# A change to a kernel

A Trainium2 kernel in raw Bass for eight cores. Each change is traced through the code before it is run; then its result is given, and at the end why.

## The inputs

From the reference program:

~~~python
D_MODEL = 1024
BATCH = 1
SEQ = 1024
DEPTH = 2
N_MIXERS = 2
N_FNET = (DEPTH + 1) // 2
N_RWKV = DEPTH // 2
FNET_GROUPS = 4
FNET_GROUP_DIM = D_MODEL // FNET_GROUPS
HEAD_DIM = 64
N_HEADS = D_MODEL // HEAD_DIM
N_DIR = 2
R_DECAY = max(32, int(round(1.8 * D_MODEL ** 0.5 / 32)) * 32)
R_AAA = max(32, int(round(1.8 * D_MODEL ** 0.5 / 32)) * 32)
R_GATE = max(32, int(round(0.6 * D_MODEL ** 0.8 / 32)) * 32)
D_FF = 256 * ((8 * D_MODEL // 3 + 255) // 256)
CONV_WIDTH = 3
RMS_EPS = 1e-6
GN_EPS = 64e-5
L2_EPS = 1e-12
kernel_name = 'hybrid_fnet_rwkv7_encoder'
_drawn_inputs = setup_inputs
def setup_inputs(seed: int = 0) -> dict:
    key = jax.random.key(seed)
    ks = iter(jax.random.split(key, 32))
    nrm = lambda shape, scale: jax.random.normal(next(ks), shape, jnp.float32) * scale
    uni = lambda shape, lo, hi: jax.random.uniform(next(ks), shape, jnp.float32, lo, hi)
    d = D_MODEL
    return {
        'x': nrm((BATCH, SEQ, d), 1.0),
        'norm_mix_g': 1.0 + nrm((DEPTH, d), 0.05),
        'norm_ffn_g': 1.0 + nrm((DEPTH, d), 0.05),
        'norm_final_g': 1.0 + nrm((d,), 0.05),
        'fnet_w_o': nrm((N_FNET, d, d), d ** -0.5),
        'fnet_b_o': nrm((N_FNET, d), 0.01),
        'rwkv_mu': uni((N_RWKV, 2, 6, d), 0.0, 0.5),
        'rwkv_w_rkv': nrm((N_RWKV, 3, d, d), d ** -0.5),
        'rwkv_w0': uni((N_RWKV, N_DIR, d), -6.0, -1.0),
        'rwkv_w1': nrm((N_RWKV, N_DIR, d, R_DECAY), d ** -0.5),
        'rwkv_w2': nrm((N_RWKV, N_DIR, R_DECAY, d), 0.1 * R_DECAY ** -0.5),
        'rwkv_a0': nrm((N_RWKV, N_DIR, d), 0.1),
        'rwkv_a1': nrm((N_RWKV, N_DIR, d, R_AAA), d ** -0.5),
        'rwkv_a2': nrm((N_RWKV, N_DIR, R_AAA, d), R_AAA ** -0.5),
        'rwkv_g1': nrm((N_RWKV, d, R_GATE), d ** -0.5),
        'rwkv_g2': nrm((N_RWKV, R_GATE, d), R_GATE ** -0.5),
        'rwkv_k_k': 0.85 + nrm((N_RWKV, d), 0.05),
        'rwkv_k_a': 1.0 + nrm((N_RWKV, d), 0.05),
        'rwkv_r_k': nrm((N_RWKV, N_HEADS, HEAD_DIM), 0.1),
        'rwkv_ln_w': 1.0 + nrm((N_RWKV, d), 0.05),
        'rwkv_ln_b': nrm((N_RWKV, d), 0.01),
        'rwkv_w_o': nrm((N_RWKV, d, d), d ** -0.5),
        'ffn_w_in': nrm((DEPTH, d, 2 * D_FF), d ** -0.5),
        'ffn_conv_w': nrm((DEPTH, CONV_WIDTH, 2 * D_FF), CONV_WIDTH ** -0.5),
        'ffn_conv_b': nrm((DEPTH, 2 * D_FF), 0.01),
        'ffn_w_out': nrm((DEPTH, D_FF, d), D_FF ** -0.5),
    }
def setup_inputs(seed=0):
    import zlib
    import numpy as np
    out = dict(_drawn_inputs(seed))
    spreads = {}
    factors = {'fnet_b_o': 4.031,
     'rwkv_w1': 8.0,
     'rwkv_w2': 8.0,
     'rwkv_a0': 3.952,
     'rwkv_ln_w': 2.882,
     'rwkv_ln_b': 21.933,
     'ffn_conv_b': 5.827}
    for name, (base, spread) in spreads.items():
        noise = np.random.default_rng([zlib.crc32(name.encode()), seed]).standard_normal(out[name].shape)
        drawn = base * np.exp(spread * noise) if base else spread * noise
        out[name] = jnp.asarray(drawn.astype(out[name].dtype))
    for name, factor in factors.items():
        out[name] = (out[name] * factor).astype(out[name].dtype)
    return out
~~~

## The kernel

This version passes the check below. Parts that the changes do not touch are left out, as marked.

~~~python
from contextlib import ExitStack
import numpy as np
import concourse.bass as bass
from concourse import mybir
F32 = mybir.dt.float32
F32R = mybir.dt.float32r
I32 = mybir.dt.int32
ALU = mybir.AluOpType
ACT = mybir.ActivationFunctionType
AX = mybir.AxisListType
P = 128
D = 1024
S = 1024
KT = D // P
HALF = 512
GROUPS = 4
# ... lines 17 to 22 left out
HD = 64
NZ = 2
CH = 64
NCH = S // CH
# ... lines 27 to 52 left out
    def sb(self, name, shape, dt=F32):
        return self.stack.enter_context(self.nc.sbuf_tensor(f"{self.stage}_{name}", shape, dt))
    def ps(self, name, shape, dt=F32):
# ... lines 56 to 58 left out
def after(eng, sem, count):
    if not (isinstance(count, int) and count <= 0):
        eng.wait_ge(sem, count)
# ... lines 62 to 68 left out
    for dst, src in ahead:
        sp.dma_start(dst, src).then_inc(done, 16)
    sp.wait_ge(done, 16 * len(ahead))
def identity(pool, idn, done, count):
    pool.memset(idn[:, :], 0.0).then_inc(done, 1)
    pool.wait_ge(done, count + 1)
    pool.affine_select(out=idn[:, :], in_=idn[:, :], compare_op=ALU.not_equal, fill=1.0, base=0, pattern=[[-1, P]],
                       channel_multiplier=1).then_inc(done, 1)
# ... lines 77 to 94 left out
def fnet(nc, sems, io, h, x_hi, x_lo, rstd, ahead):
# ... lines 96 to 107 left out
    te, to = ([h[:, 2 * u + i, :].rearrange("p (g d) -> p g d", g=GROUPS) for u in range(2)] for i in range(2))
# ... lines 109 to 116 left out
    with Buffers(nc, "fn", sems) as b:
# ... lines 118 to 140 left out
        ps = b.ps("ps", [P, 8, HALF])
# ... lines 142 to 156 left out
        with nc.Block() as block:
# ... lines 158 to 221 left out
            def _(act):
# ... lines 223 to 260 left out
                def spread(n):
                    u = n % 2
                    act.wait_ge(s["wf"], 2 * n + 2)
                    after(act, s["pe_n"], n - 1)
                    act.copy(w_hi[u], wf[u]).then_inc(s["w_hi"], 1)
# ... lines 266 to 418 left out
            def _(pe):
# ... lines 420 to 478 left out
                small = ps[:, 7, 0:2 * GROUPS].rearrange("p (g n) -> p g n", g=GROUPS)
# ... lines 480 to 483 left out
                small = ps[:, 7, 2 * GROUPS:2 * GROUPS + 2]
# ... lines 485 to 832 left out
def mix_project(nc, sems, old_sems, put_sems, io, scr, fetch, kall, h, rstd, w_hi, w_lo, w, gain, mu, pick, spare):
# ... lines 834 to 840 left out
    with Buffers(nc, "mp", sems) as b:
# ... lines 842 to 854 left out
        ps = b.ps("ps", [P, 8, HALF])
# ... lines 856 to 899 left out
        left, turns, stored = {}, {}, {}
# ... lines 901 to 1136 left out
OWN = CH * 2
BLOCKS = S // OWN
NPOS = NCH - OWN // CH
# ... lines 1140 to 1142 left out
def states(nc, sems, old_sems, put_sems, io, scr, fetch, keys, first, k_o, hn_o, wide_h, v_o, hid_o, r_o, g_o, early_tile, pc_o,
           edge):
    NB, LEN = CH // 16, NPOS * CH
    NTB = LEN // P
    BP = 2 * NB * NPOS
    HL, HH = slice(0, HD), slice(HD, P)
    half = (HL, HH)
    NPAIR = NPOS // 2
# ... lines 1151 to 1164 left out
    with Buffers(nc, "st", sems) as b:
# ... lines 1166 to 1169 left out
        kk, sq, inv, sg, ag, ep = (once[:, int(bounds[n]):int(bounds[n + 1])] for n in range(6))
# ... lines 1171 to 1195 left out
        LF, DI = ([early_tile[:, n * LEN:(n + 1) * LEN].rearrange("p (n t) -> p n t", t=CH), b.sb(f"{name}1", [P, NPOS, CH])]
# ... lines 1197 to 1202 left out
        M, Y2, Y0 = (mid_[:, n * LEN:(n + 1) * LEN].rearrange("p (n t) -> p n t", t=CH) for n in range(3))
        BT = b.sb("BT", [P, NPOS, HD])
        sub, tri, prod = (b.sb(n, [BP, 16, 16]) for n in ("sub", "tri", "prod"))
# ... lines 1206 to 1223 left out
        pm = b.ps("pm", [P, 2, 8, CH])
# ... lines 1225 to 1277 left out
        MEM_FIRST, MEM_DONE = 7, 33
# ... lines 1279 to 1316 left out
        with nc.Block() as block:
            @block.sync
            def _(sp):
# ... lines 1320 to 1326 left out
                def load_receptance(n):
# ... lines 1328 to 1331 left out
                    for tile_, dst, k, c in pieces(n):
                        src = io["w_rkv"][0, k.start * P:k.stop * P, tile_ * P + c.start:tile_ * P + c.stop]
                        sp.dma_start(dst, src.rearrange("(k p) n -> p k n", p=P)).then_inc(s_w0[tile_], 16)
                def send_blocks(t):
                    q = t % 2
                    sp.wait_ge(s["gd"], taken["L", t, 1][1])
                    for hh in range(2):
                        for k in range(NB):
                            p0 = HD * hh + 16 * k
# ... lines 1341 to 1346 left out
                def return_blocks(t):
# ... lines 1348 to 1353 left out
                    for hh in range(2):
                        for k in range(NB):
                            p0 = HD * hh + 16 * k
# ... lines 1357 to 1387 left out
            def _(pool):
                done = [0]
                def ordered(make):
                    after(pool, s["mem"], done[0])
                    make().then_inc(s["mem"], 1)
                    done[0] += 1
# ... lines 1394 to 1398 left out
                ordered(lambda: pool.affine_select(out=idn[:, :], in_=idn[:, :], compare_op=ALU.not_equal, fill=1.0, base=0,
                                                   pattern=[[-1, P]], channel_multiplier=1))
# ... lines 1401 to 1408 left out
                ordered(lambda: pool.affine_select(out=tri[:, :, :], in_=tri[:, :, :], compare_op=ALU.not_equal, fill=1.0,
                                                   base=0, pattern=[[-1, 16], [1, 16]], channel_multiplier=0))
                for hh in range(2):
                    eye = one[half[hh], hh, :]
                    ordered(lambda eye=eye: pool.affine_select(out=eye, in_=eye, compare_op=ALU.not_equal, fill=1.0, base=0,
                                                               pattern=[[-1, HD]], channel_multiplier=1))
                    up, lw = upper[half[hh], :], lower[half[hh], :]
                    of = off[half[hh], :].rearrange("p (a b) -> p a b", b=16)
                    ordered(lambda up=up: pool.affine_select(out=up, in_=up, compare_op=ALU.is_ge, fill=0.0, base=-1,
                                                             pattern=[[1, CH]], channel_multiplier=-1))
                    ordered(lambda lw=lw: pool.affine_select(out=lw, in_=lw, compare_op=ALU.is_ge, fill=0.0, base=-1,
                                                             pattern=[[-1, CH]], channel_multiplier=1))
                    ordered(lambda of=of: pool.affine_select(out=of, in_=of, compare_op=ALU.is_ge, fill=0.0, base=-1,
                                                             pattern=[[16, NB], [0, 16]], channel_multiplier=-1))
# ... lines 1423 to 1427 left out
                ordered(lambda: pool.affine_select(out=flip[:, :], in_=flip[:, :], compare_op=ALU.not_equal, fill=1.0, base=1 - P,
                                                   pattern=[[1, P]], channel_multiplier=1))
# ... lines 1430 to 1443 left out
                def values(t):
# ... lines 1445 to 1449 left out
                    src = scr["vrow"][0:LEN, t * P:(t + 1) * P].rearrange("(n s) (h i) -> s n h i", s=CH, h=2)
# ... lines 1451 to 1488 left out
            def _(act):
# ... lines 1490 to 1526 left out
                def own_hidden():
                    act.wait_ge(s["flip"], 1)
                    for g in range(2):
                        act.copy(v_back[:, g * HALF:(g + 1) * HALF],
                                 pm[:, g, :, :].rearrange("p c t -> p (c t)")).then_inc(s["vr"], 1)
# ... lines 1532 to 1562 left out
                def own_keys():
                    act.wait_ge(s_own_key, 16 * EDGE)
                    tail = kg[:, EDGE - 1, :].rearrange("p (k t) -> p k t", t=CH)
                    for dst, k0, k1 in ((k_o, 0, KT), (hid_o, KT, KT + 2)):
                        for c, src in edges(kg, 1, k0, k1):
                            act.copy(dst[:, :, c], src).then_inc(s["own"], 1)
                        act.copy(dst[:, :, WIN - 1:WIN], tail[:, k0:k1, CH - 1:CH]).then_inc(s["own"], 1)
                def body(i, early, mid, late, linked):
                    t = i + 2
                    def steps(*places):
                        for n in places if linked else ():
                            carry(i - 1, n)
                            if i == KT and n == 12:
                                act.wait_ge(s["gate"], 1)
                                for dst, src in taken_out(g_o, g_bank):
                                    act.copy(dst, src).then_inc(s["end"], 1)
                    if i == -1:
                        act.wait_ge(s["mem"], MEM_DONE)
# ... lines 1581 to 1607 left out
                    if early:
                        act.wait_ge(s["dve"], V_N * t + V_NORM)
                        after(act, s["dve"], V_N * (t - 1) + V_K)
                        act.copy(inv[:, :].rearrange("p (k h d) -> p k h d", h=2, d=HD),
                                 norm[:, :, :].unsqueeze(3).to_broadcast([P, NTB, 2, HD])).then_inc(s["act"], 1)
# ... lines 1613 to 1656 left out
            def _(dve):
# ... lines 1658 to 1669 left out
                dve.wait_ge(s["mem"], MEM_FIRST)
# ... lines 1671 to 1675 left out
                def take(kind, t, g):
                    at = place[kind, t, g]
                    dve.wait_ge(s["gram"], at + 1)
                    src = pg[:, at % 2, 0:NPAIR, :]
                    if kind == "L":
                        after(dve, s["merge"], M_N * (t - 2) + m_place["M", 1] + 1)
                        dve.tensor_tensor(pairs(LF[t % 2][:, :, :])[:, :, g, :], src,
                                          upper[:, :].unsqueeze(1).to_broadcast([P, NPAIR, CH]), ALU.mult).then_inc(s["gd"], 1)
                    else:
                        after(dve, s["merge"], M_N * t)
                        dve.tensor_tensor(slots(AR)[:, :, 1 + g, :], src,
                                          lower[:, :].unsqueeze(1).to_broadcast([P, NPAIR, CH]), ALU.mult).then_inc(s["gd"], 1)
                def substitute(t, rows):
                    if 1 in rows:
                        dve.wait_ge(s["rd"], 16 * t + 16)
                        after(dve, s["iw"], 16 * t)
                    for r in rows:
                        after(dve, s["sub"], 30 * t + 2 * (r - 1))
                        dve.tensor_tensor(prod[:, 0:r, 0:r], tri[:, 0:r, 0:r].rearrange("p s j -> p j s"),
                                          sub[:, 0:r, r:r + 1].rearrange("p s o -> p o s").to_broadcast([BP, r, r]),
                                          ALU.mult).then_inc(s["sub"], 1)
                        dve.wait_ge(s["sub"], 30 * t + 2 * r - 1)
                        dve.tensor_reduce(tri[:, r, 0:r], prod[:, 0:r, 0:r], AX.X, ALU.add).then_inc(s["sub"], 1)
                    if 15 in rows:
                        dve.wait_ge(s["sub"], 30 * t + 30)
                        dve.sem_inc(s["inv"], 1)
                def add(kind, dst, i, g):
                    at = m_place[kind, g]
                    dve.wait_ge(s["merge"], M_N * i + at + 1)
                    dve.tensor_tensor(dst[:, UNITS[g], :], pm[:, at % 2, 0:size(UNITS[g]), :], Y0[:, UNITS[g], :],
                                      ALU.add).then_inc(s["md"], 1)
                def operator(i, n):
                    g, odd = n // 2, n % 2
                    at = m_place["O", n]
                    dve.wait_ge(s["merge"], M_N * i + at + 1)
                    after(dve, s["link"], NPOS * (i - 1))
                    shape = [P, size(PAIRED[g]), 2, HD]
                    dve.tensor_tensor(ops[i % 2][:, odd::2, :, :][:, PAIRED[g]], pairs(pm[:, at % 2, 0:size(UNITS[g]), :]),
                                      one[:, :, :].unsqueeze(1).to_broadcast(shape), ALU.add).then_inc(s["md"], 1)
# ... lines 1715 to 1753 left out
                def own_inputs():
# ... lines 1755 to 1759 left out
                    for c, src in edges(hg, 2, 0, KT):
                        dve.tensor_copy(wide_h[:, :, c], src).then_inc(s["wide"], 1)
# ... lines 1762 to 1797 left out
                def own_bk(z):
# ... lines 1799 to 1801 left out
                    dve.wait_ge(s["merge"], M_N * (KT - 1))
# ... lines 1803 to 1820 left out
                def own_bonus():
# ... lines 1822 to 1826 left out
                    dve.wait_ge(s["we"], NZ)
# ... lines 1828 to 1845 left out
                def body(i, early, mid, late, linked):
# ... lines 1847 to 1850 left out
                    if i == -1:
                        dve.wait_ge(s["mem"], MEM_DONE)
# ... lines 1853 to 1896 left out
            def _(pe):
                pe.wait_ge(s["mem"], MEM_FIRST)
# ... lines 1899 to 1910 left out
                def within(kind, t, g):
# ... lines 1912 to 1925 left out
                    mm.then_inc(s["gram"], 1)
                def merge(t, *kinds):
                    lf, di, x = LF[t % 2], DI[t % 2], abk[t % 2]
                    factors = {"M": (lf, di), "Y0": (di, BT), "Y1": (M, Y0), "Y2": (M, Y1), "Y3": (M, Y2)}
                    needs = {"M": (), "Y0": (), "Y1": ("M", "Y0"), "Y2": ("Y1",), "Y3": ("Y2",), "O": ("Y3",)}
                    for at, (kind, g) in enumerate(merges):
                        if kind not in kinds:
                            continue
                        gg = g // 2 if kind == "O" else g
                        sem, value = m_taken[merges[at - 2]]
                        after(pe, s[sem], per_tile[sem] * (t if at >= 2 else t - 1) + value if at >= 2 or t else 0)
                        for need in needs[kind]:
                            sem, value = m_taken[need, gg]
                            pe.wait_ge(s[sem], per_tile[sem] * t + value)
                        if kind == "M":
                            pe.wait_ge(s["f"], t + 1)
                            pe.wait_ge(s["ir"], 128 * t + 128)
                        if kind == "Y0":
                            pe.wait_ge(s["ga"], taken["B", t, 1][1])
                        if kind == "O":
                            pe.wait_ge(s["gd"], taken["R", t, 1][1])
                        for n in range(size(UNITS[gg])):
                            j = UNITS[gg].start + n
                            if kind == "O":
                                h = half[g % 2]
                                for a in range(2):
                                    pe.matmul(pm[half[a], at % 2, n, :], AR[h, j, a, :], Y3[h, j, :], start=n == 0, stop=False)
                                continue
                            for h in half:
                                mm = pe.matmul(pm[h, at % 2, n, :], factors[kind][0][h, j, :], factors[kind][1][h, j, :],
                                               start=True, stop=True)
                        for j in range(UNITS[gg].start, UNITS[gg].stop) if kind == "O" else ():
                            hh, c = j % 2, j - j % 2 + g % 2
                            mm = pe.matmul(pm[half[1 - hh], at % 2, j - UNITS[gg].start, :], x[:, 2, c, :], one[:, hh, :], start=False,
                                           stop=j + 2 >= UNITS[gg].stop)
                        mm.then_inc(s["merge"], 1)
# ... lines 1962 to 1978 left out
                def own_hidden():
                    pe.wait_ge(s["v"], 3)
                    pe.wait_ge(s["mem"], MEM_DONE)
# ... lines 1982 to 2003 left out
                def own_norm():
                    pe.wait_ge(s["mem"], MEM_DONE)
# ... lines 2006 to 2048 left out
                def body(i, early, mid, late, linked):
                    t = i + 2
                    left = iter(range(NPOS))
# ... lines 2052 to 2143 left out
def own_output(nc, sems, io, y_o, before, last, edge, bonus, g_o, h_o, h2, n2, ahead):
    (ask, step_in, br, kv) = edge
    HL, HH = slice(0, HD), slice(HD, P)
    with Buffers(nc, "oo", sems) as b:
# ... lines 2148 to 2158 left out
        pm = b.ps("pm", [P, KT, 256])
# ... lines 2160 to 2177 left out
        with nc.Block() as block:
# ... lines 2179 to 2222 left out
            def _(act):
# ... lines 2224 to 2227 left out
                act.activation(sd[:, :, :], pm[:, :, 0:WIN], ACT.Sqrt, bias=eps[:, 0:1]).then_inc(s_a, 1)
# ... lines 2229 to 2267 left out
def own_feed_forward(nc, sems, io, out, out_stored, h2, n2, w, wo, c, gain):
    RW = FF_RING
    in_view = io["ffn_in"][1].rearrange("(k p) n -> p k n", p=P)
    with Buffers(nc, "of", sems) as b:
# ... lines 2272 to 2296 left out
        with nc.Block() as block:
# ... lines 2298 to 2311 left out
            def _(pool):
# ... lines 2313 to 2315 left out
                pool.affine_select(out=idn[:, :], in_=idn[:, :], compare_op=ALU.not_equal, fill=1.0, base=0,
                                   pattern=[[-1, P]], channel_multiplier=1).then_inc(s_mem, 1)
# ... lines 2318 to 2349 left out
            def _(act):
                def spread(i):
                    after(act, s_wo[i % RW], 16 * (i // RW))
                    after(act, s_dn, i - 1)
                    act.copy(wo_hi[i % 2][:, :, :], wo[i % RW][:, :, :]).then_inc(s_whi, 1)
# ... lines 2355 to 2411 left out
                    f = slice(hf * HALF, (hf + 1) * HALF)
                    dve.scalar_tensor_tensor(y[:, f], dn[:, hf, :], stat[:, 2:3], gain[:, f], ALU.mult, ALU.mult).then_inc(s_n, 1)
                dve.wait_ge(s_n, 3)
                dve.sem_inc(s_n, 1)
def recurrence(nc, sems, old_sems, scr, pc, first, St, spare, G, BK, ask, y_o, before):
    NP = NZ * KT
    NCH = OWN // CH
    NB = CH // 16
    G, BK = ([t[:, n] for n in range(OWN // CH)] for t in (G, BK))
    with Buffers(nc, "wkv", sems) as b:
        SV = [b.sb(f"SV{i}", [P, NP, 2, HD]) for i in range(2)]
# ... lines 2423 to 2437 stand in the diff
        off = b.sb("off", [P, CH])
        pg = b.ps("pg", [P, 2, 4, P])
        pm = b.ps("pm", [P, 2, 8, CH])
        pq = b.ps("pq", [P, 2, 8, CH])
# ... lines 2442 to 2456 stand in the diff
                def load(n, q):
                    after(sp, s["pe_x"], 2 * n - 2)
                    after(sp, s["pe_y"], 2 * n - 2)
                    after(sp, s["pe_s"], 2 * n - 2)
                    after(sp, s["tr"], 4 * n - 4)
                    for hh in range(2):
# ... lines 2463 to 2496 stand in the diff
                def ordered(make):
                    after(pool, s["mem"], done[0])
                    make().then_inc(s["mem"], 1)
                    done[0] += 1
                ordered(lambda: pool.memset(mask[:, :, :], 1.0))
                for hh in range(2):
                    for f in range(2):
                        mk = mask[HD * hh:HD * hh + HD, f, :]
                        ordered(lambda mk=mk, f=f: pool.affine_select(
                            out=mk, in_=mk, compare_op=ALU.is_ge, fill=0.0, base=f - 1, pattern=[[1, CH]],
                            channel_multiplier=-1))
# ... lines 2508 to 2524 stand in the diff
                        ordered(lambda hh=hh, q=q: pool.memset(LR[q][other[hh], :, 1 + hh, :], 0.0))
                pool.wait_ge(s["mem"], MEM_DONE)
                for n in range(NCH):
                    q = n % 2
                    pool.wait_ge(s[f"vt{q}"], 64 * (n // 2) + 64)
                    for hh in range(2):
                        after(pool, s["vc"], 2 * n + hh)
                        pool.tensor_copy(UV[q][other[hh], :, hh, :], SV[q][other[hh], :, hh, :]).then_inc(s["vc"], 1)
                pool.wait_ge(s["vc"], 2 * NCH)
                for n in range(NCH):
                    pool.wait_ge(s["tri"], 16 * n + 16)
                    after(pool, s["f"], n)
                    after(pool, s["pe_m"], 2 * n)
                    pool.tensor_tensor(F[:, :, :], LR[n % 2][:, :, 0, :], off[:, :].unsqueeze(1).to_broadcast([P, NP, CH]),
# ... lines 2539 to 2541 left out
            def _(pe):
                def gram(n, q):
                    for u in range(4):
                        bank = pairs_of_banks[u % 2]
                        after(pe, s["tri"], 16 * n + 4 * u - 4)
                        for k in range(4):
                            for hh in range(2):
                                mm = pe.matmul(bank[hh][:, k * P:(k + 1) * P], BK[q][half[hh], 4 * u + k, :, :],
                                               G[q][half[hh], 4 * u + k, hh, :, :], start=True, stop=True)
                                if k == 3:
                                    mm.then_inc(s["gram"], 1)
                def turn(n, q):
                    for u, bank in enumerate((py, pm)):
                        after(pe, s["bt"], 4 * n + 2 * u - 2)
                        for k in range(8):
                            for hh in range(2):
                                mm = pe.transpose(bank[:, hh, k, :],
                                                  BK[q][half[hh], 8 * u + k, :, :].rearrange("p f t -> p (f t)"),
                                                  idn[half[hh], half[hh]])
                                if k == 7:
                                    mm.then_inc(s["tr"], 1)
                def small(out, lhs, rhs):
                    for k in range(8):
                        for hh in range(2):
# ... lines 2566 to 2576 stand in the diff
                    after(pe, s["sv"], 4 * n)
                    pe.wait_ge(s["in"], 3)
                    for g in range(2):
                        after(pe, s["sum"], 2 * n + g - 1)
                        for k in range(8):
                            for hh in range(2):
                                j = 8 * g + k
# ... lines 2584 to 2598 stand in the diff
                            for hh in range(2):
                                j = 8 * g + k
                                mm = pe.matmul(pq[half[hh], g, k, :], BT[q][:, j, hh, :], UV[q][:, j, hh, :],
                                               start=True, stop=True)
                        mm.then_inc(s["pe_s"], 1)
                    for g in range(2):
                        after(pe, s["y"], 2 * n + g - 1)
                        pe.wait_ge(s["bt"], 4 * NCH)
                        for k in range(8):
                            j = 8 * g + k
                            for hh in range(2):
                                pe.matmul(py[half[hh], g, k, :], SV[q][:, j, hh, :], G[q][:, j, hh, 1, :], start=True,
                                          stop=False)
                            for hh in range(2):
                                mm = pe.matmul(py[half[hh], g, k, :], UV[q][:, j, hh, :], LR[q][:, j, 1 + hh, :],
                                               start=False, stop=True)
                        mm.then_inc(s["pe_y"], 1)
                for n in range(NCH):
                    gram(n, n % 2)
                    pe.wait_ge(s["mem"], MEM_IDN)
                    turn(n, n % 2)
                pe.wait_ge(s["tri"], 16 * NCH)
                for j in range(NP):
                    for h in half:
                        mm = pe.matmul(pg[h, 0, 0, j:j + 1], first[h, j, :], ask[h, j // KT, j % KT:j % KT + 1], start=True,
# ... lines 2624 to 2631 stand in the diff
                def turned(n, q):
                    for g in range(4):
                        hh, j0 = g % 2, 8 * (g // 2)
                        act.wait_ge(s["tr"], 4 * n + g + 1)
                        after(act, s["pe_s"], 2 * n - 2)
                        act.copy(BT[q][:, j0:j0 + 8, hh, :], (py, pm)[g // 2][:, hh, :, :]).then_inc(s["bt"], 1)
                def merged(n):
# ... lines 2639 to 2646 stand in the diff
                        act.wait_ge(s["pe_x"], 2 * n + g + 1)
                        act.copy(X[:, gs, :], pq[:, g, :, :]).then_inc(s["x"], 1)
# ... lines 2649 to 2656 stand in the diff
                        after(act, s["pe_y"], 2 * n)
                        for hh in range(2):
                            act.copy(SV[1 - q][half[hh], gs, hh, :], St[half[hh], gs, :]).then_inc(s["sv"], 1)
                    for g in range(2):
                        gs = slice(8 * g, 8 * g + 8)
                        act.wait_ge(s["pe_y"], 2 * n + g + 1)
                        act.copy(y_o[:, n, gs, :], py[:, g, :, :]).then_inc(s["y"], 1)
                for hh in range(2):
# ... lines 2665 to 2674 stand in the diff
                def triangles(n, q, some):
                    for g in some:
                        hh, j0 = g % 2, 4 * (g // 2)
                        dve.wait_ge(s["gram"], 8 * n + g + 1)
                        bank = pairs_of_banks[g // 2 % 2][hh]
                        for part, dst in ((other[hh], G[q][other[hh], j0:j0 + 4, hh, :, :]),
                                          (half[hh], LR[q][half[hh], j0:j0 + 4, 0:2 + hh:1 + hh, :])):
                            mk = mask[part, :, :].unsqueeze(1).to_broadcast([HD, 4, 2, CH])
                            dve.tensor_tensor(dst, bank[part, :].rearrange("p (j f t) -> p j f t", f=2, t=CH), mk,
# ... lines 2684 to 2706 stand in the diff
                        after(dve, s["st"], 2 * n + g - 1)
                        dve.tensor_tensor(sum_[:, gs, :], pq[:, g, :, :], St[:, gs, :], ALU.add).then_inc(s["sum"], 1)
                        dve.wait_ge(s["sum"], 2 * n + g + 1)
                        after(dve, s["sv"], 4 * n)
                        decay = pc[:, bass.ds(n, 1), gs].rearrange("p c j -> p (c j)").unsqueeze(2).to_broadcast([P, 8, HD])
                        dve.tensor_tensor(St[:, gs, :], sum_[:, gs, :], decay, ALU.mult).then_inc(s["st"], 1)
# ... lines 2713 to 2727 stand in the diff
    "fnet_gain": (P, D), "fnet_fold": (D, D), "fnet_nyq": (P, D), "fnet_b": (P, KT),
    "mix_gain": (P, KT), "ffn_gain": (2, P, KT), "final_gain": (P, D),
    "mu": (6, P, KT, 2), "w_rkv": (3, D, D), "w1": (D, NZ * RANK), "w2": (NZ * RANK, D),
    "a1": (D, NZ * RANK), "a2": (NZ * RANK, D), "g1": (D, RG), "g2": (RG, D), "vec": (P, 7, KT), "bias": (P, D),
    "ln": (P, 2, KT), "w_o": (D, D), "ffn_in": (2, D, 2 * DFF), "ffn_out": (2, DFF, D), "ffn_conv": (2, P, 2 * FT, 4),
    "turned": (P, S), "dirs": (P, NPOS * CH), "rows": (P, NPOS * CH), "go_on": (P, NPOS), "pick": (P, BLOCKS),
    "place": (P, 2 * S // P), "gather": (P, G_VALUE + 1), "inside": (P, WIN),
}
WHOLE = ("turned", "place", "gather")
def program(nc, io, out):
    scr = {n: nc.dram_tensor(f"scr_{n}", list(shape), F32, kind="Internal").ap() for n, shape in {
# ... lines 2739 to 2746 stand in the diff
    with ExitStack() as shared:
        out_stored = shared.enter_context(nc.semaphore("out_stored"))
        everywhere = shared.enter_context(nc.sbuf_tensor("everywhere", [P, KT * S + S], F32))
        fetch = shared.enter_context(nc.sbuf_tensor("fetch", [P, G_VALUE + 1], I32))
        h = everywhere[:, 0:KT * S].rearrange("p (k t) -> p k t", k=KT)
        rstd = everywhere[:, KT * S:]
        kall = everywhere[:, 0:NPOS * LINE].rearrange("p (n k t) -> p n k t", k=KT + 2, t=CH)
        first_sems, mix_sems, put_sems, states_sems, later_sems = (Semaphores(nc) for _ in range(5))
        def act_pair(b, name, shape):
            return b.sb(name + "_hi", shape, F32R), b.sb(name + "_lo", shape, F32R)
        with Buffers(nc, "l0", first_sems) as top:
# ... lines 2758 to 2769 left out
            feed_forward(nc, first_sems, "f0", h, rstd, ff_gain, x_hi, x_lo, ff_w, io["ffn_in"][0], io["ffn_out"][0], taps,
                         scr["h"].rearrange("(c p) (k t) -> c p k t", p=P, t=CH), ahead, io["w_rkv"][1],
                         [mix_w[:, 0, :], mix_w[:, 1, :]] + [t[:, :, :].rearrange("p k n -> p (k n)") for t in ff_w])
            mix_project(nc, mix_sems, first_sems, put_sems, io, scr, fetch, kall, h, rstd, x_hi, x_lo, mix_w, mix_gain, mu, pick, ff_w)
        first_sems.free()
        with Buffers(nc, "l1", later_sems) as top:
            first = top.sb("first", [P, NZ * KT, HD])
            k_o = top.sb("k_o", [P, KT, WIN])
            widths = [KT * (WIN + 2), KT * WIN, KT * (WIN + 2), KT * WIN, KT * WIN, 2 * WIN]
            spare = top.sb("own", [P, sum(widths)])
# ... lines 2780 to 2784 left out
            pc = top.sb("pc", [P, OWN // CH, NZ * KT])
            edge = [top.sb(n, [P, NZ, KT] + more) for n, more in (("ask", []), ("step", [2]), ("br", []), ("kv", []))]
            early_tile = top.sb("early", [P, 5 * NPOS * CH])
            states(nc, states_sems, mix_sems, put_sems, io, scr, fetch, everywhere, first, k_o, hn_o, wide_h, v_o, hid_o, r_o, g_o,
# ... lines 2789 to 2791 left out
            bonus, last = k_o, top.sb("last", [P, NZ * KT, HD])
# ... lines 2793 to 2795 left out
            recurrence(nc, later_sems, states_sems, scr, pc, first, last, spare[:, widths[0] + widths[1]:], G, BK, edge[0], y_o, before)
# ... lines 2797 to 2847 left out
    for z, on in enumerate((ahead, ~ahead)):
# ... lines 2849 to 2876 left out
def layout(x, norm_mix_g, norm_ffn_g, norm_final_g, fnet_w_o, fnet_b_o, rwkv_mu, rwkv_w_rkv, rwkv_w0, rwkv_w1,
# ... lines 2878 to 2882 left out
    half, last = by_group[:, 0:P], np.zeros((P, D), np.float32)
# ... lines 2884 to 2909 left out
def kernel(**inputs):
# ... lines 2911 to 2921 left out
    for name, shape in INPUTS.items():
        assert maps[0][name].shape == shape, (name, maps[0][name].shape, shape)
        io[name] = nc.dram_tensor(name, list(shape), I32 if name in WHOLE else F32, kind="ExternalInput").ap()
# ... lines 2925 to 2928 left out
~~~

## The check

Each version is built for the chip and then run in the instruction-level simulator with its race detector on. The run must end, and the outputs must be finite and agree with the reference within bounds. A version can fail by a data race, a semaphore race, a deadlock, NaN or inf, wrong values, a read of memory that it has not written, or a refusal by the build. The simulator fills memory that was never written with NaN and refuses most reads of bytes that still belong to an earlier tile.

## Change 1, to the kernel above

~~~diff
--- before.py
+++ after.py
@@ -2423,15 +2423,15 @@
         UV = [b.sb(f"UV{i}", [P, NP, 2, HD]) for i in range(2)]
         LR = [b.sb(f"LR{i}", [P, NP, 3, CH]) for i in range(2)]
         BT = [b.sb(f"BT{i}", [P, NP, 2, HD]) for i in range(2)]
-        sub = b.sb("sub", [P, 16, 16])
-        inv = b.sb("inv", [P, 16, 16])
+        sub = [b.sb(f"sub{i}", [P, 16, 16]) for i in range(2)]
+        inv = b.sb("inv", [P, 2, 16, 16])
         prod = b.sb("prod", [P, 16, 16])
-        DI = b.sb("DI", [P, NP, CH])
+        DI, DIt = ([b.sb(f"{n}{i}", [P, NP, CH]) for i in range(2)] for n in ("DI", "DIt"))
         F = b.sb("F", [P, NP, CH])
-        M = b.sb("M", [P, NP, CH])
-        DIt = b.sb("DIt", [P, NP, CH])
-        invt = b.sb("invt", [P, 16, 16])
-        U1, U2, U3 = (b.sb(f"U{i}", [P, NP, HD]) for i in range(3))
+        M = (b.sb("M", [P, NP, CH]), DI[0])
+        invt = sub
+        U1, U2 = (b.sb(f"U{i}", [P, NP, HD]) for i in range(2))
+        U3 = U1
         X, sum_ = (spare[:, i * NP * HD:(i + 1) * NP * HD].rearrange("p (j t) -> p j t", t=HD) for i in range(2))
         idn = b.sb("idn", [P, P])
         mask = b.sb("mask", [P, 2, CH])
@@ -2442,15 +2442,21 @@
         py = b.ps("py", [P, 2, 8, CH])
         pairs_of_banks = ([pg[:, n, :, :].rearrange("p k c -> p (k c)") for n in range(2)],
                           [pq[:, n, :, :].rearrange("p k c -> p (k c)") for n in range(2)])
-        names = ("mem", "in", "vt0", "vt1", "gram", "tri", "tr", "bt", "wr", "rd", "sub", "inv", "iw", "ir", "f", "pe_m", "m",
-                 "pe_x", "x", "pe_u1", "u1", "pe_u2", "u2", "pe_u3", "u3", "pe_u", "u", "vc", "pe_s", "sum", "st", "sv", "pe_y",
+        names = ("mem", "in", "vt0", "vt1", "gram", "tri", "tr", "bt", "wr0", "wr1", "rd", "sub", "inv", "iw", "ir", "irt", "f", "pe_m", "m",
+                 "uv", "pe_x", "x", "pe_u1", "u1", "pe_u2", "u2", "pe_u3", "u3", "pe_u", "u", "vc", "pe_s", "sum", "st", "sv", "pe_y",
                  "y", "ask", "before")
         s = {n: b.sem(f"s_{n}") for n in names}
-        MEM_MASK, MEM_IDN, MEM_DONE = 5, 7, 18
+        MEM_MASK, MEM_IDN, MEM_INV, MEM_DONE = 5, 7, 10, 21
         HL = slice(0, HD)
         HH = slice(HD, P)
         half = (HL, HH)
         other = (HH, HL)
+        def send_half(eng, n, hh):
+            eng.wait_ge(s["tri"], 16 * n + 16)
+            for k in range(NB):
+                p0 = HD * hh + 16 * k
+                eng.dma_start(scr["blocks"][n, hh, k].rearrange("j s t -> s j t"),
+                              LR[n][p0:p0 + 16, :, 0, 16 * k:16 * k + 16]).then_inc(s[f"wr{n}"], 16)
         with nc.Block() as block:
             @block.sync
             def _(sp):
@@ -2463,34 +2469,34 @@
                         for z, rows in enumerate((scr["vrow"][NPOS * CH:S, :], scr["own_vt"])):
                             vsrc = rows[n * CH:(n + 1) * CH, :].rearrange("s (t h i) -> s t h i", t=KT, h=2)
                             sp.dma_start(SV[q][other[hh], z * KT:(z + 1) * KT, hh, :], vsrc[:, :, hh, :]).then_inc(s[f"vt{q}"], 16)
-                def exchange(n, q):
+                def take_in(n):
+                    sp.wait_ge(s[f"wr{n}"], 128)
+                    sp.dma_start(sub[n][:, :, :].rearrange("p s t -> p (s t)"),
+                                 scr["blocks"][n].rearrange("h k j s t -> (h k j) (s t)")).then_inc(s["rd"], 16)
+                def put_back(n):
+                    sp.wait_ge(s["inv"], n + 1)
+                    for name, t in (("inverse", inv[:, n, :, :]), ("inverse_t", invt[n][:, :, :])):
+                        sp.dma_start(scr[name][n].rearrange("h k j s t -> (h k j) (s t)"),
+                                     t.rearrange("p s t -> p (s t)")).then_inc(s["iw"], 16)
+                def spread(n, dst, name, landed):
+                    sp.wait_ge(s["iw"], 32 * n + 32)
                     for hh in range(2):
-                        sp.wait_ge(s["tri"], 16 * n + 16)
                         for k in range(NB):
                             p0 = HD * hh + 16 * k
-                            sp.dma_start(scr["blocks"][hh, k].rearrange("j s t -> s j t"),
-                                         LR[q][p0:p0 + 16, :, 0, 16 * k:16 * k + 16]).then_inc(s["wr"], 16)
-                    sp.wait_ge(s["wr"], 128 * n + 128)
-                    after(sp, s["inv"], n)
-                    sp.dma_start(sub[:, :, :].rearrange("p s t -> p (s t)"),
-                                 scr["blocks"].rearrange("h k j s t -> (h k j) (s t)")).then_inc(s["rd"], 16)
-                    sp.wait_ge(s["inv"], n + 1)
-                    sp.dma_start(scr["inverse"].rearrange("h k j s t -> (h k j) (s t)"),
-                                 inv[:, :, :].rearrange("p s t -> p (s t)")).then_inc(s["iw"], 16)
-                    sp.dma_start(scr["inverse_t"].rearrange("h k j s t -> (h k j) (s t)"),
-                                 invt[:, :, :].rearrange("p s t -> p (s t)")).then_inc(s["iw"], 16)
-                    sp.wait_ge(s["iw"], 32 * n + 32)
-                    after(sp, s["pe_u"], 2 * n)
-                    for dst, src in ((DI, "inverse"), (DIt, "inverse_t")):
-                        for hh in range(2):
-                            for k in range(NB):
-                                p0 = HD * hh + 16 * k
-                                sp.dma_start(dst[p0:p0 + 16, :, 16 * k:16 * k + 16],
-                                             scr[src][hh, k].rearrange("j s t -> s j t")).then_inc(s["ir"], 16)
+                            sp.dma_start(dst[n][p0:p0 + 16, :, 16 * k:16 * k + 16],
+                                         scr[name][n, hh, k].rearrange("j s t -> s j t")).then_inc(s[landed], 16)
                 for n in range(NCH):
                     load(n, n % 2)
                 for n in range(NCH):
-                    exchange(n, n % 2)
+                    send_half(sp, n, 0)
+                    take_in(n)
+                sp.wait_ge(s["mem"], MEM_DONE)
+                put_back(0)
+                spread(0, DI, "inverse", "ir")
+                put_back(1)
+                spread(0, DIt, "inverse_t", "irt")
+                spread(1, DI, "inverse", "ir")
+                spread(1, DIt, "inverse_t", "irt")
             @block.gpsimd
             def _(pool):
                 done = [0]
@@ -2508,17 +2514,18 @@
                 ordered(lambda: pool.memset(idn[:, :], 0.0))
                 ordered(lambda: pool.affine_select(out=idn[:, :], in_=idn[:, :], compare_op=ALU.not_equal, fill=1.0,
                                                    base=0, pattern=[[-1, P]], channel_multiplier=1))
-                ordered(lambda: pool.memset(inv[:, :, :], 0.0))
-                ordered(lambda: pool.affine_select(out=inv[:, :, :], in_=inv[:, :, :], compare_op=ALU.not_equal,
-                                                   fill=1.0, base=0, pattern=[[-1, 16], [1, 16]],
-                                                   channel_multiplier=0))
+                ordered(lambda: pool.memset(inv[:, :, :, :], 0.0))
+                for n in range(2):
+                    ordered(lambda n=n: pool.affine_select(out=inv[:, n, :, :], in_=inv[:, n, :, :], compare_op=ALU.not_equal,
+                                                           fill=1.0, base=0, pattern=[[-1, 16], [1, 16]],
+                                                           channel_multiplier=0))
                 ordered(lambda: pool.memset(off[:, :], 1.0))
                 for hh in range(2):
                     mk = off[HD * hh:HD * hh + HD, :].rearrange("p (a b) -> p a b", b=16)
                     ordered(lambda mk=mk: pool.affine_select(
                         out=mk, in_=mk, compare_op=ALU.is_ge, fill=0.0, base=-1, pattern=[[16, NB], [0, 16]],
                         channel_multiplier=-1))
-                for t in (DI, DIt):
+                for t in (*DI, *DIt):
                     ordered(lambda t=t: pool.memset(t[:, :, :], 0.0))
                 for hh in range(2):
                     for q in range(2):
@@ -2566,11 +2573,12 @@
                             mm = pe.matmul(out(half[hh], k), lhs(half[hh], k), rhs(half[hh], k), start=True, stop=True)
                     return mm
                 def merge(n):
-                    pe.wait_ge(s["ir"], 256 * n + 256)
+                    pe.wait_ge(s["ir"], 128 * n + 128)
                     pe.wait_ge(s["f"], n + 1)
                     pe.wait_ge(s["bt"], 4 * NCH)
+                    after(pe, s["u3"], 2 * n)
                     for g in range(2):
-                        small(lambda h, k: pm[h, g, k, :], lambda h, k: DI[h, 8 * g + k, :],
+                        small(lambda h, k: pm[h, g, k, :], lambda h, k: DI[n][h, 8 * g + k, :],
                               lambda h, k: F[h, 8 * g + k, :]).then_inc(s["pe_m"], 1)
                 def advance(n, q, landed):
                     pe.wait_ge(s[f"vt{q}"], landed)
@@ -2584,15 +2592,20 @@
                                 mm = pe.matmul(pq[half[hh], g, k, :], G[q][:, j, hh, 0, :], SV[q][:, j, hh, :],
                                                start=True, stop=True)
                         mm.then_inc(s["pe_x"], 1)
-                    for out, ps, left, right, need in (("pe_u1", pm, M, X, "x"), ("pe_u2", pq, M, U1, "u1"),
-                                                       ("pe_u3", pm, M, U2, "u2"), ("pe_u", pq, DIt, U3, "u3")):
+                    for out, ps, left, right, need in (("pe_u1", pm, M[n], X, "x"), ("pe_u2", pq, M[n], U1, "u1"),
+                                                       ("pe_u3", pm, M[n], U2, "u2"), ("pe_u", pq, DIt[n], U3, "u3")):
+                        if out == "pe_u":
+                            pe.wait_ge(s["irt"], 128 * n + 128)
                         for g in range(2):
                             pe.wait_ge(s["m"], 2 * n + 2)
                             pe.wait_ge(s[need], 2 * n + g + 1)
                             small(lambda h, k: ps[h, g, k, :], lambda h, k: left[h, 8 * g + k, :],
                                   lambda h, k: right[h, 8 * g + k, :]).then_inc(s[out], 1)
+                    if n + 1 < NCH:
+                        merge(n + 1)
                     for g in range(2):
-                        pe.wait_ge(s["u"], 4 * n + 2 * g + 2)
+                        pe.wait_ge(s["u"], 2 * n + g + 1)
+                        pe.wait_ge(s["uv"], 2 * n + g + 1)
                         pe.wait_ge(s["vc"], 2 * n + 2)
                         pe.wait_ge(s["bt"], 4 * NCH)
                         for k in range(8):
@@ -2624,8 +2637,8 @@
                                        stop=True)
                 mm.then_inc(s["ask"], 1)
                 pe.wait_ge(s["mem"], MEM_DONE)
+                merge(0)
                 for n in range(NCH):
-                    merge(n)
                     advance(n, n % 2, 64 * (n // 2 + 1))
             @block.scalar
             def _(act):
@@ -2639,8 +2652,7 @@
                     for g in range(2):
                         gs = slice(8 * g, 8 * g + 8)
                         act.wait_ge(s["pe_m"], 2 * n + g + 1)
-                        after(act, s["pe_u"], 2 * n)
-                        act.copy(M[:, gs, :], pm[:, g, :, :]).then_inc(s["m"], 1)
+                        act.copy(M[n][:, gs, :], pm[:, g, :, :]).then_inc(s["m"], 1)
                 def advanced(n, q):
                     for g in range(2):
                         gs = slice(8 * g, 8 * g + 8)
@@ -2649,8 +2661,9 @@
                     for g in range(2):
                         gs = slice(8 * g, 8 * g + 8)
                         act.wait_ge(s["pe_u"], 2 * n + g + 1)
-                        for hh in range(2):
-                            act.copy(UV[q][half[hh], gs, hh, :], pq[half[hh], g, :, :]).then_inc(s["u"], 1)
+                        act.copy(UV[q][HL, gs, 0, :], pq[HL, g, :, :]).then_inc(s["u"], 1)
+                    if n + 1 < NCH:
+                        merged(n + 1)
                     for g in range(2):
                         gs = slice(8 * g, 8 * g + 8)
                         act.wait_ge(s["st"], 2 * n + g + 1)
@@ -2665,10 +2678,11 @@
                     act.copy(SV[0][half[hh], :, hh, :], first[half[hh], :, :]).then_inc(s["in"], 1)
                 for n in range(NCH):
                     turned(n, n % 2)
+                    send_half(act, n, 1)
                 act.wait_ge(s["ask"], 1)
                 act.copy(before[:, :, :].rearrange("p z k -> p (z k)"), pg[:, 0, 0, 0:NP]).then_inc(s["before"], 1)
+                merged(0)
                 for n in range(NCH):
-                    merged(n)
                     advanced(n, n % 2)
             @block.vector
             def _(dve):
@@ -2684,23 +2698,26 @@
                                               ALU.mult).then_inc(s["tri"], 1)
                 def substitute(n):
                     dve.wait_ge(s["rd"], 16 * n + 16)
-                    after(dve, s["iw"], 32 * n)
                     for t in range(1, 16):
                         after(dve, s["sub"], 30 * n + 2 * (t - 1))
-                        dve.tensor_tensor(prod[:, 0:t, 0:t], inv[:, 0:t, 0:t].rearrange("p s j -> p j s"),
-                                          sub[:, 0:t, t:t + 1].rearrange("p s o -> p o s").to_broadcast([P, t, t]),
+                        dve.tensor_tensor(prod[:, 0:t, 0:t], inv[:, n, 0:t, 0:t].rearrange("p s j -> p j s"),
+                                          sub[n][:, 0:t, t:t + 1].rearrange("p s o -> p o s").to_broadcast([P, t, t]),
                                           ALU.mult).then_inc(s["sub"], 1)
                         dve.wait_ge(s["sub"], 30 * n + 2 * t - 1)
-                        dve.tensor_reduce(inv[:, t, 0:t], prod[:, 0:t, 0:t], AX.X, ALU.add).then_inc(s["sub"], 1)
+                        dve.tensor_reduce(inv[:, n, t, 0:t], prod[:, 0:t, 0:t], AX.X, ALU.add).then_inc(s["sub"], 1)
                     dve.wait_ge(s["sub"], 30 * n + 30)
-                    dve.tensor_copy(invt[:, :, :], inv[:, :, :].rearrange("p t j -> p j t")).then_inc(s["inv"], 1)
+                    dve.tensor_copy(invt[n][:, :, :], inv[:, n, :, :].rearrange("p t j -> p j t")).then_inc(s["inv"], 1)
                 def solved(n):
                     for ready, ps, done, dst in (("pe_u1", pm, "u1", U1), ("pe_u2", pq, "u2", U2), ("pe_u3", pm, "u3", U3)):
                         for g in range(2):
                             gs = slice(8 * g, 8 * g + 8)
                             dve.wait_ge(s[ready], 2 * n + g + 1)
                             dve.tensor_tensor(dst[:, gs, :], ps[:, g, :, :], X[:, gs, :], ALU.add).then_inc(s[done], 1)
-                def advanced(n):
+                def advanced(n, q):
+                    for g in range(2):
+                        gs = slice(8 * g, 8 * g + 8)
+                        dve.wait_ge(s["pe_u"], 2 * n + g + 1)
+                        dve.tensor_copy(UV[q][HH, gs, 1, :], pq[HH, g, :, :]).then_inc(s["uv"], 1)
                     for g in range(2):
                         gs = slice(8 * g, 8 * g + 8)
                         dve.wait_ge(s["pe_s"], 2 * n + g + 1)
@@ -2713,15 +2730,14 @@
                 dve.tensor_copy(St[:, :, :], first[:, :, :]).then_inc(s["in"], 1)
                 dve.wait_ge(s["mem"], MEM_MASK)
                 triangles(0, 0, range(8))
-                triangles(1, 1, range(4))
-                dve.wait_ge(s["mem"], MEM_DONE)
+                triangles(1, 1, range(8))
+                dve.wait_ge(s["mem"], MEM_INV)
                 substitute(0)
-                triangles(1, 1, range(4, 8))
                 substitute(1)
                 dve.wait_ge(s["in"], 3)
                 for n in range(NCH):
                     solved(n)
-                    advanced(n)
+                    advanced(n, n % 2)
 INPUTS = {
     "x_tok": (S, D), "x_mirror": (FOLD, D), "x_feat": (D, S), "alt": (1, FOLD + 2),
     "cos_tok": (FOLD, FOLD + 2), "sin_tok": (FOLD, FOLD), "grp": (P, 6 * P), "nyq": (HD, 5 * P),
@@ -2739,8 +2755,8 @@
         "h": (NCH * P, KT * CH), "own_rstd": (P, WIN + 2), "key": (NCH * P, LINE), "vt": (2 * S, HALF),
         "snaps": ((SNAPS + 1) * P, KT * CH), "parts": (2, CH // 16, NPOS, 16, 16), "solved": (2, CH // 16, NPOS, 16, 16),
         "own_vt": (OWN, D),
-        "blocks": (2, CH // 16, NZ * KT, 16, 16), "inverse": (2, CH // 16, NZ * KT, 16, 16),
-        "inverse_t": (2, CH // 16, NZ * KT, 16, 16)}.items()}
+        "blocks": (2, 2, CH // 16, NZ * KT, 16, 16), "inverse": (2, 2, CH // 16, NZ * KT, 16, 16),
+        "inverse_t": (2, 2, CH // 16, NZ * KT, 16, 16)}.items()}
     scr["vrow"] = scr["vt"].rearrange("(s b) n -> s (b n)", b=2)
     scr["keys"] = scr["key"].rearrange("(c p) (k t) -> c p k t", p=P, t=CH)
     scr["snap"] = scr["snaps"].rearrange("(b p) (k t) -> b p k t", p=P, t=CH)
~~~

### Trace

1. The hunks in order.
 - Buffers: `sub` becomes a pair. `inv` becomes [P,2,16,16]. `DI` and `DIt` become pairs. `M` is (new tile, `DI[0]`), `invt = sub`, `U3 = U1`.
 - Semaphores: `wr` splits into `wr0`/`wr1`, and `irt` and `uv` are added. MEM_INV is 10 and MEM_DONE is 21. `send_half` is added.
 - Sync queue: `exchange` is split into `take_in`, `put_back` and `spread`. The waits `after(sp, s["inv"], n)` and `after(sp, s["pe_u"], 2 * n)` are gone.
 - Pool: `inv` gets two selects, and four tiles are zeroed instead of two.
 - PE: `merge` waits `ir` 128n+128 and `u3` 2n. `irt` is waited before `pe_u`. merge(1) moves inside advance(0). The `u`/`uv` waits are new.
 - Act: `M[n]` is written, only the low half of `UV` is copied, `send_half(act, n, 1)` is added, and merged(1) moves.
 - DVE: `inv`/`sub` are indexed by n, the `iw` wait is gone, the high half of `UV` is copied here, and all of triangles(1) runs before substitute(0).
 - DRAM: `blocks`, `inverse` and `inverse_t` gain a leading 2.

2. Do the `mem` counts agree? Mask 1+4 = 5, `idn` 7, `inv` memset 8, its selects 9 and 10, which gives MEM_INV. `off` takes 11 to 13, the four `DI`/`DIt` memsets 14 to 17, and the `LR` memsets (2 hh by 2 q) reach 21. They agree. `sp.wait_ge(s["mem"], MEM_DONE)` precedes any `spread`, so the zeroing of `DI`/`DIt` comes before the DMAs.

3. Space. `sub` +1 KiB, `inv` +1, `DI`/`DIt` +8, `invt` -1, `U` -4, `M` 0: net +5 KiB per partition. The total depends on tiles in left-out lines and cannot be formed.

4. Is `M[1]` = `DI[0]` overwritten while still read? `DI[0]` is read only by merge(0) as `lhs`. Act writes `M[1]` after `pe_m` >= 3, an increment on a merge(1) matmul. MATMULs complete in program order, so merge(0) has finished reading. The DMA fill of `DI[0]` has to precede merge(0) through `ir`, which step 9 takes up.

5. `invt = sub`: `dve.tensor_copy(invt[n]...)` runs after `dve.wait_ge(s["sub"], 30 * n + 30)`, when the last reader of `sub[n]` is done. `put_back(n)` waits `inv` >= n+1, so it sends finished bytes. `U3 = U1`: DVE writes U3 group 0 after `pe_u3` >= 1, later than every `pe_u2` matmul that reads U1. For n=1, U1 is written after `pe_u1` >= 3, later than `pe_u` of n=0.

6. PSUM. merge(1) writes `pm` after `u3` >= 2, the DVE's last read of `pm` for n=0. advance(1) writes `pm` after `m` >= 4, so act's read is over. `pq` bank g is read by act on partitions 0-63 and by DVE on 64-127. The PSUM page of the Trainium skill says different quadrants of one bank may be accessed together, and these are quadrants 0-1 against 2-3. The `pe_s` matmul into bank g waits `u` and `uv` >= 2n+g+1, one increment from each engine per g. No collision appears.

7. Could the queues lock? PE in advance(0) reaches merge(1), which needs `ir` 256, `f` 2 and `u3` 2. Pool gives `f` 2 after `tri` 32 and `pe_m` 2. The sync queue needs `inv` 2, and DVE gives that before solved(0). Act copies `u` first and then runs merged(1), while PE issues merge(1) before it waits on `u`. Act's send_half(0) waits `tri` 16, which DVE gives from gram(0). gram(1) needs `tri` up to 28, also independent of act. There is no cycle.

8. Now the removed sync waits. Which increments can meet `dve.wait_ge(s["rd"], 16 * n + 16)` for n=0? take_in(0) issues a DMA into `sub[0]` with +16 on `rd`. The queue then runs send_half(sp,1,0), which waits `tri` >= 32, and take_in(1), which waits `wr1` >= 128 and issues a DMA into `sub[1]` with +16 on the same `rd`. What could order the second after the first's completion? `tri` 32 comes from triangles(1,1,range(8)), which now stands before substitute(0) and never waits on `rd`. `wr1` comes from sync and act DMAs gated by `tri`. Neither waits on `rd`. Formerly exchange(0)'s `sp.wait_ge(s["inv"], n + 1)` held the second load until substitute(0) had passed its `rd` wait. That wait now stands in put_back, behind both take_in calls, and no wait on `rd` has taken its place.
 The DMA page of the Trainium skill says that completion is not FIFO per issuing engine, and that with two DMAs in flight on one semaphore the later one's engine completions can fill the earlier one's count. If both can be in flight, `rd` >= 16 can be met by a mix, and substitute(0) could read `sub[0]` before all of it lands. The suspicion stands.

9. The same question for `ir`. spread(0, DI) issues 8 DMAs (+128). Then put_back(1) waits `inv` >= 2. spread(0, DIt) waits `iw` >= 32. spread(1, DI) waits `iw` >= 64 and issues 8 more on `ir`. DVE raises `inv` to 2 from substitute(1), which reads `sub[1]` and never looks at `ir`. `iw` 64 says that both inverses reached DRAM. If spread(0, DI) could still be in flight then, PE's `pe.wait_ge(s["ir"], 128 * n + 128)` at n=0 could be met by seven DMAs of the first group and one of the second. The former `after(sp, s["pe_u"], 2 * n)` held the second group until PE had finished with n=0. By time the write-back round trip usually separates them.

10. `irt`: spread(0, DIt) and spread(1, DIt) have between them only spread(1, DI)'s issue and `iw` waits already met. PE's `irt` >= 128 for n=0 can be met by a mix of both, with the two groups almost back to back.

11. Is `iw` ambiguous too? spread(0, DI) waits `iw` >= 32 on the sync queue before put_back(1) issues, so its 32 come only from put_back(0). 64 is the full total. `wr0` and `wr1` each count exactly 8 DMAs, four from sync and four from act, with one wait at 128. Both are sound. The split of `wr` shows the kind of separation that `rd`, `ir` and `irt` lack.

12. Bytes and operands. `blocks[n, hh, k]` is (16,16,16), rearranged as before. `scr[...][n]` gives 128 rows of 256. In both loops `LR[n]` is the old `LR[q]`, since NCH = OWN // CH = 2. `inv[:, n, 0:t, 0:t]` starts at partition 0, as `sub[n]` does. Nothing there is illegal or unwritten.

13. Weighing. The data flow, buffer reuse, PSUM banks and queue order hold under their waits. What is in doubt is single-semaphore counting across DMAs that may be in flight together: `rd` first, then `ir` and `irt`. `rd` is met first, at substitute(0). Wrong values would need an unlucky landing order, so the detector's complaint would come before them. The doubt is whether the detector treats same-queue DMAs as ordered, and the unformed space total. The forecast is a semaphore race on `rd`.

Verdict before the run: it fails with a semaphore race (chance of passing: 27 in 100).

### Result

The version failed with a semaphore race.

~~~text
SemaphoreRace: PE (I-15237) waits for semaphore $115 wkv_s_irt >= 128, which can be met by SP (I-14706) (incremented it to 16), SP (I-14707) (incremented it to 32), SP (I-14708) (incremented it to 48), SP (I-14709) (incremented it to 64), SP (I-14710) (incremented it to 80), SP (I-14711) (incremented it to 96), SP (I-14712) (incremented it to 112), SP (I-14713) (incremented it to 128) and also by SP (I-14724) (incremented it to 144), SP (I-14725) (incremented it to 160), SP (I-14726) (incremented it to 176), SP (I-14727) (incremented it to 192), SP (I-14728) (incremented it to 208), SP (I-14729) (incremented it to 224), SP (I-14730) (incremented it to 240), SP (I-14731) (incremented it to 256): on hardware the wait may pass after either.
~~~

## Trying a fix

Step 10 found it: PE's `irt` wait for 128 can also be met by the increments shown as 144 to 256, from `spread(1, DIt, ...)`. Steps 8 and 9 suspect the same slip on `rd` and `ir`. The sync queue must see each first group land before issuing the second.

~~~diff
--- before.py
+++ after.py
@@ -2472,4 +2472,5 @@
                 def take_in(n):
                     sp.wait_ge(s[f"wr{n}"], 128)
+                    after(sp, s["rd"], 16 * n)
                     sp.dma_start(sub[n][:, :, :].rearrange("p s t -> p (s t)"),
                                  scr["blocks"][n].rearrange("h k j s t -> (h k j) (s t)")).then_inc(s["rd"], 16)
@@ -2481,4 +2482,5 @@
                 def spread(n, dst, name, landed):
                     sp.wait_ge(s["iw"], 32 * n + 32)
+                    after(sp, s[landed], 128 * n)
                     for hh in range(2):
                         for k in range(NB):
~~~

At n=1 the new waits are for 16 on `rd` and 128 on `ir` and `irt`, each the full total of the first group. The second group is then ordered after the increments that the consumer counts. These waits depend only on DMAs already issued, so they add no cycle, and no semaphore or byte of space is added. The remaining risk is a fault in the changed buffer reuse that the first message hid; the traced order makes that less likely. Chance of passing: 82 in 100.

The patched version passed the check.

The pass confirms that the reported `irt` race is gone. The version was not run on a chip. "The sync queue must see each first group land" is too strong: a semaphore per n would also do. The patch cures the fault; it does not let the n=0 and n=1 transfers overlap within `irt`, which a semaphore per n would. No run tested the `rd` wait alone.

## Why change 1 failed

The skill's DMA page decides the case: completion is not FIFO per issuing engine, and with two DMAs in flight on one semaphore the later one's increments can fill the count. The removed `after(sp, s["pe_u"], 2 * n)` kept the n=1 loads back until PE had finished the `pe_u` products of n=0. A chip could be harmed: PE could read blocks of `DIt[0]` that still hold the memset zeros (not run).

The trace in hindsight. Step 10 reached the reported pair, using the rule quoted in step 8.

- Step 7, "gram(1) needs `tri` up to 28": the last wait is 16 + 12 - 4 = 24.
- Step 10, "`iw` waits already met": `spread(1, DI, ...)` is the first to wait for 64; only the repeat in `spread(1, DIt, ...)` is already met.
- Step 13, "The forecast is a semaphore race on `rd`": the message names `irt`.

The result settles the doubt whether the detector takes DMAs of one queue as ordered for a semaphore count: it does not. The space doubt of step 3 rested on left-out lines; the patched version passed with the same tiles, so they fit. Its `rd`, `ir` and `irt` stay shared, but each second group is issued after the first group's full count. It leaves `iw`, which step 11 rightly found sound, as it was.

To carry over. When a change issues a second batch of DMAs earlier, or removes a wait between two batches, check each completion semaphore that both batches share and on which a wait counts only the first: the second batch must not be issued until the first has reached its full count or that wait has passed. Otherwise passing the wait does not prove that the first batch has landed, even on one queue. A wait for the total of both batches needs no such order.
